# A change to a kernel

A Trainium2 kernel in raw Bass. Each change is traced through the code before it is run; then its result is given, and at the end why.

## The inputs

From the reference program:

~~~python
D_MODEL = 1024
BATCH = 1
SEQ = 256
DEPTH = 2
N_A_LAYERS = DEPTH // 2
N_B_LAYERS = DEPTH - N_A_LAYERS
A_HEADS = 16
A_HEAD_DIM = D_MODEL // A_HEADS
MOBA_BLOCK = 256
MOBA_TOPK = 3
MOBA_QCHUNK = 64
B_HEADS = 8
B_HEAD_DIM = D_MODEL // (2 * B_HEADS)
B_QBLOCK = 128
D_FF = 128 * (-(-8 * D_MODEL // (3 * 128)))
CONV_WIDTH = 3
ROPE_THETA = 500000.0
ROPE_FRACTION = 4
LN_EPS = 1e-5
SUBLN_EPS = 1e-5
DEEPNORM_ALPHA = (2 * DEPTH) ** 0.25
DEEPNORM_BETA = (8 * DEPTH) ** -0.25
kernel_name = "yoco_moba_diffattn_convffn_deepnorm"
_drawn_inputs = setup_inputs
def setup_inputs(seed: int = 0) -> dict:
    key = jax.random.key(seed)
    ks = jax.random.split(key, 16)
    D = D_MODEL
    f32 = jnp.float32
    nrm = lambda k, shape, s: jax.random.normal(k, shape, f32) * s
    x = jax.random.normal(ks[0], (BATCH, SEQ, D), f32)
    offsets = jax.random.randint(ks[1], (BATCH, 1), 0, 1024, dtype=jnp.int32)
    positions = offsets + jnp.arange(SEQ, dtype=jnp.int32)[None, :]
    qkv_scale = jnp.concatenate([jnp.ones((2 * D,), f32), jnp.full((D,), DEEPNORM_BETA, f32)])
    a_w_qkv = nrm(ks[2], (N_A_LAYERS, D, 3 * D), D ** -0.5) * qkv_scale
    a_w_o = nrm(ks[3], (N_A_LAYERS, D, D), D ** -0.5 * DEEPNORM_BETA)
    kv_scale = jnp.concatenate([jnp.ones((D,), f32), jnp.full((D,), DEEPNORM_BETA, f32)])
    w_kv_shared = nrm(ks[4], (D, 2 * D), D ** -0.5) * kv_scale
    b_w_q = nrm(ks[5], (N_B_LAYERS, D, D), D ** -0.5)
    b_w_o = nrm(ks[6], (N_B_LAYERS, D, D), D ** -0.5 * DEEPNORM_BETA)
    b_lambda = nrm(ks[7], (N_B_LAYERS, 4, B_HEAD_DIM), 0.1)
    b_subln_g = 1.0 + nrm(ks[8], (N_B_LAYERS, 2 * B_HEAD_DIM), 0.02)
    ln_g = 1.0 + nrm(ks[9], (DEPTH, 2, D), 0.02)
    ln_b = nrm(ks[10], (DEPTH, 2, D), 0.02)
    ffn_w_in = nrm(ks[11], (DEPTH, D, 2 * D_FF), D ** -0.5)
    ffn_conv_w = nrm(ks[12], (DEPTH, CONV_WIDTH, D_FF), CONV_WIDTH ** -0.5)
    ffn_conv_b = nrm(ks[13], (DEPTH, D_FF), 0.01)
    ffn_w_out = nrm(ks[14], (DEPTH, D_FF, D), D_FF ** -0.5 * DEEPNORM_BETA)
    return {"x": x, "positions": positions, "a_w_qkv": a_w_qkv, "a_w_o": a_w_o,
            "w_kv_shared": w_kv_shared, "b_w_q": b_w_q, "b_w_o": b_w_o,
            "b_lambda": b_lambda, "b_subln_g": b_subln_g, "ln_g": ln_g, "ln_b": ln_b,
            "ffn_w_in": ffn_w_in, "ffn_conv_w": ffn_conv_w, "ffn_conv_b": ffn_conv_b,
            "ffn_w_out": ffn_w_out}
def setup_inputs(seed=0):
    import zlib
    import numpy as np
    out = dict(_drawn_inputs(seed))
    spreads = {}
    factors = {'b_subln_g': 23.923, 'ffn_conv_b': 8.0}
    for name, (base, spread) in spreads.items():
        noise = np.random.default_rng([zlib.crc32(name.encode()), seed]).standard_normal(out[name].shape)
        drawn = base * np.exp(spread * noise) if base else spread * noise
        out[name] = __import__('jax').numpy.asarray(drawn.astype(out[name].dtype))
    for name, factor in factors.items():
        out[name] = (out[name] * factor).astype(out[name].dtype)
    return out
~~~

## The kernel

This version passes the check below. Parts that the changes do not touch are left out, as marked.

~~~python
import math
from contextlib import ExitStack
import concourse.bass as bass
import numpy as np
from concourse import mybir
F32 = mybir.dt.float32
F32R = mybir.dt.float32r
I32 = mybir.dt.int32
ALU = mybir.AluOpType
ACT = mybir.ActivationFunctionType
AX = mybir.AxisListType
P = 128
RAW_RING = 3
RING = 4
CHUNK = 2048
FIRST = 3
PIECES = 4
WARM_UP = (6, 2, 2)
X_ORDER = (0, 2, 1, 3)
MASKED = -1e30
SUM_EPS = 1e-5
ROPE_THETA = 500000.0
TWO_PI = 2.0 * math.pi
ROUND = 1.5 * 2.0 ** 23
def two_pi_pieces():
    rest, pieces = TWO_PI, []
    for _ in range(3):
        e = math.floor(math.log2(rest)) - 11
        piece = math.floor(rest / 2.0 ** e) * 2.0 ** e
        pieces.append(piece)
        rest -= piece
    return pieces
STEPS = {
# ... lines 34 to 56 left out
TURN_FILLS = ("qkT", "probT", "outT")
LANDING, FIRST_LANDING = 4.8, {3: 9.5, 4: 12.5, 5: 15.5}
HOP = 0.2
PATIENCE = {"split_hi": 7.0, "split_lo": 5.0, "drain": 1.0, "rope": 2.0, "out_hi": -1.5, "out_lo": -1.0}
def mixer_schedule(layer, first_chunk):
    A = layer == 0
    after = {}
    def add(step, *needs):
        after[step] = [n for n in needs if n in after]
# ... lines 66 to 85 left out
        for half in range(2):
# ... lines 87 to 136 left out
        for st in range(2):
# ... lines 138 to 189 left out
        engine, takes = STEPS[step[0]]
# ... lines 191 to 196 left out
        order[engine].append(step)
        if step[0] in TURN_FILLS:
            turn_bank_free = None
        elif step[0] in ("qkT_out", "probT_out") or not A and step[0] == "out_lo":
            turn_bank_free = end[step]
    return order
def yoco_trunk(nc, x, positions, a_w_qkv, a_w_o, w_kv_shared, b_w_q, b_w_o, b_lambda, b_subln_g,
               ln_g, ln_b, ffn_w_in, ffn_conv_w, ffn_conv_b, ffn_w_out, out):
    SEQ, D = x.shape[1], x.shape[2]
    LAYERS = ln_g.shape[0]
    DFF = ffn_w_out.shape[1]
    ST, KT = SEQ // P, D // P
    FT = DFF // P
    GROUPS = FT // 2
    HALF = D // 2
    ALPHA = (2 * LAYERS) ** 0.25
    SCALE = 64 ** -0.5
    LAMBDA_INIT = 0.8 - 0.6 * math.exp(-0.3 * (LAYERS // 2))
    ROT = 8
    assert (SEQ, D, LAYERS, FT % 2) == (256, 1024, 2, 0)
    QKV_CHUNKS, WO_CHUNKS = 12, 4
    LAYER_CHUNKS = QKV_CHUNKS + WO_CHUNKS + 3 * GROUPS
    CHUNKS = LAYERS * LAYER_CHUNKS
    MAPS = 16
    POOL_SPLITS = {}
    for layer in range(LAYERS):
        c = layer * LAYER_CHUNKS + QKV_CHUNKS + WO_CHUNKS
        POOL_SPLITS[2 * layer, 0] = ([(c + 1, 0)], [])
        c = (layer + 1) * LAYER_CHUNKS
        if layer + 1 < LAYERS:
            for st in range(ST):
                POOL_SPLITS[2 * layer + 1, st] = ([(c, 0), (c, 1), (c + 1, 1)] if st == 0 else [(c + 2, 0)], [])
    POOL_PARTS = [part for n in range(2 * LAYERS) for st in range(ST) for part in POOL_SPLITS.get((n, st), ([], []))[0]]
    POOL_CHUNKS = sorted({c for c, _ in POOL_PARTS})
    SHARED = LAYER_CHUNKS + 1
    BY_HALVES = [QKV_CHUNKS + WO_CHUNKS + 1, SHARED, LAYER_CHUNKS + QKV_CHUNKS + WO_CHUNKS + 1]
    def pool_count(c, half):
        return POOL_PARTS.index((c, half)) + 1
    def by_vector(c):
        return (c, 1) not in POOL_PARTS
    schedule = [mixer_schedule(layer, layer * LAYER_CHUNKS) for layer in range(LAYERS)]
    fills = [(layer,) + step for layer in range(LAYERS) for step in schedule[layer]["PE"]
             if step[0] in TURN_FILLS]
    fill_of = {fill: n for n, fill in enumerate(fills)}
    def ffn_chunk(layer, i, which):
        base = layer * LAYER_CHUNKS + QKV_CHUNKS + WO_CHUNKS
        if which == 2:
            return base + 3 * i + 2 if i == GROUPS - 1 else base + 3 * i + 4
        return base + 3 * i - 1 + which if i > 0 else base + which
    def up_of(peeled, tt):
        if peeled == "first":
            return wide[2 + tt][:, 0:SEQ]
        return up_bank[tt][:, 0:SEQ] if peeled == "last" else up_sum[:, tt, :]
    def gate_of(peeled, tt):
        if peeled == "first":
            return wide[2 + tt][:, SEQ:2 * SEQ]
        return gate_bank[tt][:, 0:SEQ] if peeled == "last" else gate_sum[:, tt, :]
    def x_position(n, f):
        return X_ORDER.index(f) if n == 0 else f
    def sums_before(t, layer):
        return 2 * (t - 2 * layer) - 2
    with ExitStack() as ctx:
        def sb(name, shape, dt=F32):
            return ctx.enter_context(nc.sbuf_tensor(name, shape, dt))
        def sem(name):
            return ctx.enter_context(nc.semaphore(name))
        raw = [sb(f"raw{s}", [P, CHUNK]) for s in range(RAW_RING)]
        w_hi = [sb(f"w_hi{s}", [P, CHUNK], F32R) for s in range(RING)]
        w_lo = [sb(f"w_lo{s}", [P, CHUNK], F32R) for s in range(RING)]
        xs = sb("xs", [P, ST, D])
# ... lines 267 to 273 left out
        oT_lo = sb("oT_lo", [P, KT, SEQ], F32R)
        hT_hi = [oT_hi[:, 2 * b:2 * b + 2, :] for b in range(2)]
        hT_lo = [oT_lo[:, 2 * b:2 * b + 2, :] for b in range(2)]
        masked = sb("masked", [P, 2, 3 * P])
        probs = sb("probs", [P, 4, 3 * P])
# ... lines 279 to 281 left out
        recips = sb("recips", [P, 4, ST])
        head_rows = sb("head_rows", [P, 2, SEQ])
        head_out = sb("head_out", [P, ST, P])
        squares = sb("squares", [P, ST, P])
        mean_sq = sb("mean_sq", [P, 2, ST])
        rms_inv = sb("rms_inv", [P, 2, ST])
        conv = headT[0][:, 0:2, :]
        gelu = headT[0][:, 2:4, :]
        hidden = headT[0][:, 4:6, :]
        up_sum = headT[1][:, 0:2, :]
        gate_sum = headT[1][:, 2:4, :]
        gain = sb("gain", [P, 2, D])
        shift = sb("shift", [P, 2, D])
        conv_rows = sb("conv_rows", [4 * FT, LAYERS, P])
        conv_cols = sb("conv_cols", [P, LAYERS, 4 * FT])
        stats = sb("stats", [P, ST, 2, 6])
        moments = sb("moments", [P, ST, 2])
        var_eps = sb("var_eps", [P, ST])
        std_inv = sb("std_inv", [P, ST])
        minus_half = sb("minus_half", [P, ST])
        ident = sb("ident", [P, P])
        causal = sb("causal", [P, 3 * P])
        zeros = sb("zeros", [P, 4 * P], F32R)
        pos_i = sb("pos_i", [P, ST], I32)
        pos_f = sb("pos_f", [P, ST])
        freq = sb("freq", [P, ROT])
        angle = sb("angle", [P, ST, ROT])
        turns = sb("turns", [P, ST, ROT])
        whole = sb("whole", [P, ST, ROT])
        small = sb("small", [P, ST, ROT])
        sines = sb("sines", [P, 2, ST, ROT])
# ... lines 313 to 325 left out
        def bank(name):
            return ctx.enter_context(nc.psum_tensor(name, [P, 512], F32))
        wide = [bank(f"wide{b}") for b in range(4)]
# ... lines 329 to 334 left out
        hi_done, lo_done, chunk_used = sem("hi_done"), sem("lo_done"), sem("chunk_used")
        x_in = [sem(f"x_in{f}") for f in range(2 * ST)]
        pos_in, small_in, norm_in, out_stored = sem("pos_in"), sem("small_in"), sem("norm_in"), sem("out_stored")
# ... lines 338 to 340 left out
        pool_step, dve_step = sem("pool_step"), sem("dve_step")
# ... lines 342 to 350 left out
        y_done, var_done, std_done, norm_x_done = sem("y_done"), sem("var_done"), sem("std_done"), sem("norm_x_done")
        up0_done, gate0_done = sem("up0_done"), sem("gate0_done")
        stats_done, head_rows_done, zeros_done = sem("stats_done"), sem("head_rows_done"), sem("zeros_done")
# ... lines 354 to 364 left out
        def _(sp):
            def load_x(f):
                st, half = divmod(f, 2)
                cols = slice(half * HALF, (half + 1) * HALF)
                sp.dma_start(xs[:, st, cols], x[0, st * P:(st + 1) * P, cols]).then_inc(x_in[f], 16)
            def load_small():
                sp.dma_start(lam_in[:, :, :], bass.AP(tensor=b_lambda.tensor, offset=b_lambda.offset,
                                                          ap=[[0, P], [64, 4], [1, 64]])
                               ).then_inc(small_in, 16)
                sp.dma_start(sub_g[:, :], b_subln_g[0].rearrange("(p o) -> p o", o=1)).then_inc(small_in, 16)
                for layer in range(LAYERS):
                    sp.dma_start(conv_rows[0:3 * FT, layer, :],
                                   ffn_conv_w[layer].rearrange("t (j p) -> (t j) p", p=P)).then_inc(small_in, 16)
                    sp.dma_start(conv_rows[3 * FT:4 * FT, layer, :],
                                   ffn_conv_b[layer].rearrange("(j p) -> j p", p=P)).then_inc(small_in, 16)
            load_x(0)
            def load(c, dst, src):
                if c >= RAW_RING and not by_vector(c - RAW_RING):
                    sp.wait_ge(pool_lo_done, pool_count(c - RAW_RING, 1))
                    if c - RAW_RING == SHARED:
                        sp.wait_ge(shared_lo_done, 1)
                elif c >= RAW_RING:
                    sp.wait_ge(lo_done, c - RAW_RING + 1)
                slot = c % RAW_RING
                sp.dma_start(dst(raw[slot][:, :]), src).then_inc(raw_in[slot], 16)
            for layer in range(LAYERS):
                base = layer * LAYER_CHUNKS
# ... lines 392 to 424 left out
                def load_in(i, which):
                    load(ffn_chunk(layer, i, which),
                         lambda r: r.rearrange("p (k n) -> p k n", k=KT),
                         w_in[:, :, bass.ds(which * DFF + i * 2 * P, 2 * P)])
                def load_out(i):
                    load(ffn_chunk(layer, i, 2),
                         lambda r: r.rearrange("p (k n) -> p k n", k=2), w_out[:, bass.ds(2 * i, 2), :])
                load_in(0, 0)
                load_in(0, 1)
                def load_group(i):
                    load_in(i, 0)
                    load_in(i, 1)
                    load_out(i - 1)
                load_group(1)
                for i in range(2, GROUPS):
                    load_group(i)
                load_out(GROUPS - 1)
            for st in range(ST):
                for half in range(2):
                    cols = slice(half * HALF, (half + 1) * HALF)
                    sp.wait_ge(norm_x_done, 4 * (2 * LAYERS - 1) + 2 * st + half + 1)
                    sp.dma_start(out[0, st * P:(st + 1) * P, cols], xs[:, st, cols]).then_inc(out_stored, 16)
            sp.wait_ge(out_stored, 16 * 2 * ST)
        @block.gpsimd
        def _(pool):
            nc.gpsimd.memset(ident[:, :], 0.0).then_inc(pool_step, 1)
            pool.wait_ge(pool_step, 1)
            nc.gpsimd.affine_select(ident[:, :], ident[:, :], pattern=[[-1, P]], compare_op=ALU.not_equal,
                                    fill=1.0, base=0, channel_multiplier=1).then_inc(consts_done, 1)
            for r in range(ROT):
                inv = 1.0 / np.float32(ROPE_THETA) ** np.float32(r * 2.0 / (2 * ROT))
                nc.gpsimd.memset(freq[:, r:r + 1], float(np.float32(inv)))
            n_links = [1]
            def pool_link(ins):
                n_links[0] += 1
                ins.then_inc(pool_step, 1)
                pool.wait_ge(pool_step, n_links[0])
            pool.wait_ge(pos_in, 16 * ST)
            pool_link(nc.gpsimd.tensor_copy(pos_f[:, :], pos_i[:, :]))
            for st in range(ST):
                last = nc.gpsimd.tensor_scalar(angle[:, st, :], freq[:, :], pos_f[:, st:st + 1], None, ALU.mult)
            pool_link(last)
            pieces = two_pi_pieces()
            pool_link(nc.gpsimd.memset(small[:, :, :], 0.0))
            for times in (4096.0, 1.0):
# ... lines 470 to 492 left out
            def pool_split_lo(c, half):
                if half == 0 and c in BY_HALVES:
                    pool.wait_ge(half_hi_done, BY_HALVES.index(c) + 1)
                else:
                    pool.wait_ge(hi_done, c + 1)
                part = slice(half * CHUNK // 2, (half + 1) * CHUNK // 2)
                nc.gpsimd.tensor_tensor(w_lo[c % RING][:, part], raw[c % RAW_RING][:, part],
                                        w_hi[c % RING][:, part].bitcast(F32), ALU.subtract).then_inc(pool_lo_done, 1)
            pool.wait_ge(lo_done, FIRST)
            for n in range(2 * LAYERS):
                if n % 2 == 0:
                    pool.wait_ge(*((norm_x_done, 4 * n) if n else (proj_drained, 6)))
                    for tile, src in ((gain, ln_g), (shift, ln_b)):
                        pool.dma_start(tile[:, :, :], bass.AP(tensor=src.tensor, offset=src.offset + n * D,
# ... lines 507 to 512 left out
                for st in range(ST):
# ... lines 514 to 519 left out
                    if (n, st) == (2 * LAYERS - 1, 0):
                        for half in range(2):
                            cols = slice(half * HALF, (half + 1) * HALF)
                            pool.wait_ge(scaled_done, half + 1)
                            nc.gpsimd.tensor_tensor(xs[:, 0, cols], xs[:, 0, cols], shift[:, n % 2, cols],
                                                    ALU.add).then_inc(norm_x_done, 1)
                    for c, half in after:
                        pool_split_lo(c, half)
        @block.scalar
        def _(act):
# ... lines 530 to 532 left out
            def split_hi(c, half=None):
                if c >= CHUNKS:
                    return
                part = slice(0, CHUNK) if half is None else slice(half * CHUNK // 2, (half + 1) * CHUNK // 2)
                act.wait_ge(raw_in[c % RAW_RING], 16 * (c // RAW_RING + 1))
                if c >= RING:
                    act.wait_ge(chunk_used, c - RING + 1)
                ins = nc.scalar.activation(w_hi[c % RING][:, part], raw[c % RAW_RING][:, part], ACT.Copy)
                if half != 0:
                    ins.then_inc(hi_done, 1)
                elif c in BY_HALVES:
                    ins.then_inc(half_hi_done, 1)
            def xT_hi_part(n, fills=range(4)):
                for f in fills:
                    act.wait_ge(xT_filled, 4 * n + x_position(n, f) + 1)
                    st, half = divmod(f, 2)
                    nc.scalar.activation(xT_hi[:, 4 * half:4 * half + 4, st * P:(st + 1) * P],
                                         side[f][:, :].rearrange("p (k q) -> p k q", k=4),
                                         ACT.Copy).then_inc(xhi_done, 1)
            def first_piece(c, q):
                if c == 0:
                    act.wait_ge(piece_in[q] if q < PIECES - 1 else raw_in[c], 16)
                else:
                    act.wait_ge(first_in[c] if q < PIECES // 2 else raw_in[c], 16)
                part = slice(q * CHUNK // PIECES, (q + 1) * CHUNK // PIECES)
                nc.scalar.activation(w_hi[c][:, part], raw[c][:, part], ACT.Copy).then_inc(
                    hi_pieces if q < PIECES - 1 else hi_done, 1)
            for c in range(FIRST):
# ... lines 561 to 569 left out
            for layer in range(LAYERS):
                base = layer * LAYER_CHUNKS
                for kind, m, *rest in schedule[layer]["ACT"]:
                    if kind == "split_hi":
                        split_hi(m, rest[0])
                    elif kind == "drain":
                        g, mat = divmod(m, 3)
                        act.wait_ge(chunk_used, base + 2 * m + 2)
                        if mat < 2 and (layer, g) != (0, 0):
                            before = (layer, "qkT", m - 3, 1) if g else (layer - 1, "qkT", m + 3, 1)
                            act.wait_ge(turn_filled, fill_of[before] + 1)
                        for st in range(ST):
                            dst = rows[mat][:, st, :] if mat < 2 else v_rows[:, st, g * HALF:(g + 1) * HALF]
                            nc.scalar.activation(dst, wide[2 * (m % 2) + st][:, :], ACT.Copy).then_inc(proj_drained, 1)
                    elif kind == "qkT_out":
                        (g, mat), f = divmod(m, 3), rest[0]
# ... lines 586 to 629 left out
                    elif kind == "out_hi" and layer == 0:
                        act.wait_ge(pv_done, 2 * m + 2)
                        nc.scalar.activation(oT_hi[:, m, :], out_bank[:, 0:SEQ], ACT.Copy).then_inc(ohi_done, 1)
                    elif kind == "out_hi":
                        act.wait_ge(turn_filled, fill_of[(1, "outT", m)] + 1)
# ... lines 635 to 641 left out
                def ffn_group(i, peeled):
                    t = GROUPS * layer + i
                    cu, cg = ffn_chunk(layer, i, 0), ffn_chunk(layer, i, 1)
                    first = peeled == "first"
                    if first:
                        for st in range(ST):
                            act.wait_ge(*((tokens_done, layer + 1) if st == 0 else (chunk_used, cg + 1)))
                            nc.scalar.activation(token_rows[:, st, :], wide[st][:, :], ACT.Copy).then_inc(tokens_out, 1)
                            split_hi((cu, cg)[st] + RING)
                    for tt in range(2):
                        if first:
                            act.wait_ge(first_done, 2 * layer + tt + 1)
                        elif peeled != "last":
                            act.wait_ge(up_summed, sums_before(t, layer) + tt + 1)
                        elif tt == 0:
                            act.wait_ge(up0_done, t - layer)
                        else:
                            act.wait_ge(chunk_used, cu + 1)
                        nc.scalar.activation(conv[:, tt, :], up_of(peeled, tt), ACT.Identity,
                                             scale=conv_cols[:, layer, bass.ds(2 * FT + 2 * i + tt, 1)],
                                             bias=conv_cols[:, layer, bass.ds(3 * FT + 2 * i + tt, 1)]
                                             ).then_inc(tap_done, 1)
                    if peeled == "last":
                        split_hi(cu + RING, 0)
                    for tt in range(2):
                        act.wait_ge(conv_done, 2 * t + tt + 1)
                        if t > 0:
                            act.wait_ge(hidden_done, 2 * t + tt - 1)
                        nc.scalar.activation(gelu[:, tt, :], conv[:, tt, :], ACT.Gelu_apprx_tanh).then_inc(gelu_done, 1)
                    if peeled == "last":
                        split_hi(cu + RING, 1)
                    elif not first:
                        split_hi(cu + RING)
                        split_hi(cg + RING)
                    into = hT_hi[1 if peeled == "last" else 0]
                    for tt in range(2):
                        act.wait_ge(hidden_done, 2 * t + tt + 1)
                        if tt == 0 and peeled in ("second", "middle"):
                            act.wait_ge(chunk_used, cg + 2)
                        nc.scalar.activation(into[:, tt, :], hidden[:, tt, :], ACT.Copy).then_inc(hhi_done, 1)
                    if peeled == "last":
                        split_hi(cg + RING, 0)
                        split_hi(cg + RING, 1)
                    if peeled in ("second", "middle"):
                        split_hi(cg + 1 + RING)
# ... lines 687 to 696 left out
                else:
                    act.wait_ge(gained_done, 1)
                    act.wait_ge(std_done, ST * (2 * LAYERS - 1) + 1)
                    for half in range(2):
                        cols = slice(half * HALF, (half + 1) * HALF)
# ... lines 702 to 704 left out
        def _(dve):
            steps = {"n": 0}
            def link(ins):
                steps["n"] += 1
                ins.then_inc(dve_step, 1)
                dve.wait_ge(dve_step, steps["n"])
            def split_lo(c, half=None):
                if c >= CHUNKS or not by_vector(c):
                    return
                part = slice(0, CHUNK) if half is None else slice(half * CHUNK // 2, (half + 1) * CHUNK // 2)
                dve.wait_ge(hi_done, c + 1)
                count = 1
                if c in POOL_CHUNKS and half == 1:
                    dve.wait_ge(pool_lo_done, pool_count(c, 0))
                if not by_vector(c - 1):
                    dve.wait_ge(pool_lo_done, pool_count(c - 1, 1))
                    count = 2 if by_vector(c - 2) else 3
                ins = nc.vector.tensor_tensor(w_lo[c % RING][:, part], raw[c % RAW_RING][:, part],
                                              w_hi[c % RING][:, part].bitcast(F32), ALU.subtract)
                if half != 0:
                    ins.then_inc(lo_done, count)
            def split_shared_lo():
                part = slice(0, CHUNK // 2)
                dve.wait_ge(half_hi_done, BY_HALVES.index(SHARED) + 1)
                nc.vector.tensor_tensor(w_lo[SHARED % RING][:, part], raw[SHARED % RAW_RING][:, part],
                                        w_hi[SHARED % RING][:, part].bitcast(F32), ALU.subtract).then_inc(shared_lo_done, 1)
            def xT_lo_part(n, fills):
                for f in fills:
                    dve.wait_ge(xhi_done, 4 * n + x_position(n, f) + 1)
                    st, half = divmod(f, 2)
                    part = (slice(None), slice(4 * half, 4 * half + 4), slice(st * P, (st + 1) * P))
                    nc.vector.tensor_tensor(xT_lo[part], side[f][:, :].rearrange("p (k q) -> p k q", k=4),
                                            xT_hi[part].bitcast(F32), ALU.subtract).then_inc(xlo_done, 1)
            def residual(n, st, half):
                add_residual(n, st, half)
                statistics(st, half)
            def statistics(st, half):
                nc.vector.bn_stats(stats[:, st, half, :], xs[:, st, half * HALF:(half + 1) * HALF]).then_inc(stats_done, 1)
            def add_residual(n, st, half):
                part = xs[:, st, half * HALF:(half + 1) * HALF]
                if (st, half) == (1, 1):
                    dve.wait_ge(chunk_used, (n // 2) * LAYER_CHUNKS + (QKV_CHUNKS + WO_CHUNKS if n % 2 == 0
                                                                       else LAYER_CHUNKS))
                else:
                    dve.wait_ge(y_done, 3 * n + 2 * st + half + 1)
                link(nc.vector.scalar_tensor_tensor(part, part, ALPHA, wide[2 * st + half][:, :], ALU.mult, ALU.add))
            def layer_norm(n, st):
                dve.wait_ge(stats_done, 4 * n + 2 * st + 2)
                link(nc.vector.bn_aggr(moments[:, st, :], stats[:, st, :, :].rearrange("p a b -> p (a b)")))
                nc.vector.tensor_scalar(var_eps[:, st:st + 1], moments[:, st, 1:2], SUM_EPS, None,
                                        ALU.add).then_inc(var_done, 1)
                if st == 0:
                    dve.wait_ge(norm_in, 32 * (n // 2 + 1))
                for half in range(2):
                    cols = slice(half * HALF, (half + 1) * HALF)
                    last = nc.vector.scalar_tensor_tensor(xs[:, st, cols], xs[:, st, cols], moments[:, st, 0:1],
                                                          gain[:, n % 2, cols], ALU.subtract, ALU.mult)
                if (n, st) == (2 * LAYERS - 1, 0):
                    last.then_inc(gained_done, 1)
                    return
                link(last)
                dve.wait_ge(std_done, ST * n + st + 1)
                for half in range(2):
                    cols = slice(half * HALF, (half + 1) * HALF)
                    nc.vector.scalar_tensor_tensor(xs[:, st, cols], xs[:, st, cols], std_inv[:, st:st + 1],
                                                   shift[:, n % 2, cols], ALU.mult, ALU.add).then_inc(norm_x_done, 1)
            nc.vector.memset(zeros[:, :].bitcast(F32), 0.0).then_inc(zeros_done, 1)
            def first_piece(c, q):
                dve.wait_ge(*((hi_pieces, (PIECES - 1) * c + q + 1) if q < PIECES - 1 else (hi_done, c + 1)))
                part = slice(q * CHUNK // PIECES, (q + 1) * CHUNK // PIECES)
                nc.vector.tensor_tensor(w_lo[c][:, part], raw[c][:, part], w_hi[c][:, part].bitcast(F32),
                                        ALU.subtract).then_inc(lo_pieces if q < PIECES - 1 else lo_done, 1)
            for c in range(FIRST):
                for q in range(PIECES):
                    if c == 0 and q < 2:
                        xT_lo_part(0, X_ORDER[q:q + 1])
                    elif c == 1 and q == 0:
                        xT_lo_part(0, X_ORDER[2:4])
                    first_piece(c, q)
            dve.wait_ge(sines_done, 1)
            link(nc.vector.tensor_tensor(small[:, :, :], sines[:, 1], sines[:, 1], ALU.mult))
            for h in range(2):
                nc.vector.tensor_scalar(cos2[:, :, h * ROT:(h + 1) * ROT], small[:, :, :], -2.0, 1.0, ALU.mult, ALU.add)
                last = nc.vector.tensor_scalar(sin2[:, :, h * ROT:(h + 1) * ROT], sines[:, 0], 2.0 * h - 1.0, None,
                                               ALU.mult)
            link(last)
            dve.wait_ge(consts_done, 3)
            for layer in range(LAYERS):
                base = layer * LAYER_CHUNKS
                for kind, m, *rest in schedule[layer]["DVE"]:
# ... lines 795 to 800 left out
                            def over_heads(table, a, b):
                                return table[:, st, a:b].unsqueeze(1).broadcast_to([P, KT, b - a])
# ... lines 803 to 831 left out
                    elif kind == "norm":
# ... lines 833 to 846 left out
                        nc.vector.scalar_tensor_tensor(eps_sq[:, m % 4, :], sums[:, a, :], SUM_EPS, sums[:, a, :],
                                                       ALU.mult, ALU.mult).then_inc(eps_done, 1)
                    elif kind == "mean":
                        dve.wait_ge(squares_done, m + 1)
                        dve.wait_ge(eps_done, m + 1)
                        nc.vector.scalar_tensor_tensor(mean_sq[:, m % 2, :], mean_sq[:, m % 2, :], 1.0 / P,
                                                       eps_sq[:, m % 4, :], ALU.mult, ALU.add).then_inc(mean_sq_done, 1)
                    elif kind == "subln":
                        dve.wait_ge(rms_done, m + 1)
# ... lines 856 to 884 left out
                def ffn_group(i, peeled):
                    t = GROUPS * layer + i
                    cu, cg = ffn_chunk(layer, i, 0), ffn_chunk(layer, i, 1)
                    first = peeled == "first"
                    if first:
                        split_lo(cu + RING)
                        split_lo(cg + RING)
                    summed = peeled in ("second", "middle")
                    def add_parts(tt, total, bank, ready, done):
                        dve.wait_ge(*ready[tt])
                        nc.vector.tensor_reduce(total[:, tt, :], bank[tt][:, :].rearrange("p (a q) -> p q a", a=2),
                                                AX.X, ALU.add).then_inc(done, 1)
                    for tt in range(2):
                        up = up_of(peeled, tt)
                        if summed:
                            add_parts(tt, up_sum, up_bank, ((up0_done, t - layer), (chunk_used, cu + 1)), up_summed)
                        dve.wait_ge(tap_done, 2 * t + tt + 1)
                        link(nc.vector.scalar_tensor_tensor(conv[:, tt, 1:SEQ], up[:, 0:SEQ - 1],
                                                            conv_cols[:, layer, bass.ds(FT + 2 * i + tt, 1)],
                                                            conv[:, tt, 1:SEQ], ALU.mult, ALU.add))
                        nc.vector.scalar_tensor_tensor(conv[:, tt, 2:SEQ], up[:, 0:SEQ - 2],
                                                       conv_cols[:, layer, bass.ds(2 * i + tt, 1)],
                                                       conv[:, tt, 2:SEQ], ALU.mult, ALU.add).then_inc(conv_done, 1)
                    b = 1 if peeled == "last" else 0
                    def make_hidden(tt):
                        dve.wait_ge(gelu_done, 2 * t + tt + 1)
                        if first:
                            dve.wait_ge(first_done, 2 * layer + tt + 1)
                        elif summed:
                            dve.wait_ge(gate_summed, sums_before(t, layer) + tt + 1)
                        elif tt == 0:
                            dve.wait_ge(gate0_done, t - layer)
                        else:
                            dve.wait_ge(chunk_used, cg + 1)
                        if t > 0:
                            dve.wait_ge(hhi_done, 2 * t + tt - 1)
                        nc.vector.tensor_tensor(hidden[:, tt, :], gelu[:, tt, :], gate_of(peeled, tt),
                                                ALU.mult).then_inc(hidden_done, 1)
                    def make_h_lo(tt):
                        dve.wait_ge(hhi_done, 2 * t + tt + 1)
                        nc.vector.tensor_tensor(hT_lo[b][:, tt, :], hidden[:, tt, :], hT_hi[b][:, tt, :].bitcast(F32),
                                                ALU.subtract).then_inc(hlo_done, 1)
                    if not first:
                        split_lo(cu + RING)
                    if summed:
                        for tt in range(2):
                            add_parts(tt, gate_sum, gate_bank, ((gate0_done, t - layer), (chunk_used, cg + 1)),
                                      gate_summed)
                    for tt in range(2):
                        make_hidden(tt)
                    if peeled in ("second", "middle"):
                        split_lo(cg + RING)
                    for tt in range(2):
                        make_h_lo(tt)
                    if peeled in ("second", "middle"):
                        split_lo(cg + 1 + RING)
                    elif peeled == "last" and cg + RING == SHARED:
                        split_shared_lo()
                ffn_group(0, "first")
                if layer == 0:
                    dve.wait_ge(small_in, 16 * 6)
                    link(nc.vector.tensor_tensor(lam_prod[:, :, :], lam_in[:, :, :].rearrange("p (a b) d -> p a b d", b=2)[:, :, 0, :],
                                                 lam_in[:, :, :].rearrange("p (a b) d -> p a b d", b=2)[:, :, 1, :], ALU.mult))
                    nc.vector.tensor_reduce(lam_dot[:, :], lam_prod[:, :, :], AX.X, ALU.add).then_inc(lam_dot_done, 1)
                    nc.vector.tensor_scalar(sub_gain[:, :], sub_g[:, :], 1.0 - LAMBDA_INIT, None, ALU.mult)
                ffn_group(1, "second")
                for i in range(2, GROUPS - 1):
                    ffn_group(i, "middle")
                ffn_group(GROUPS - 1, "last")
                n, c = 2 * layer + 1, base + LAYER_CHUNKS
                residual(n, 0, 0)
                residual(n, 0, 1)
                layer_norm(n, 0)
                add_residual(n, 1, 0)
                if layer + 1 < LAYERS:
                    xT_lo_part(n + 1, (0,))
                statistics(1, 0)
                if layer + 1 < LAYERS:
                    xT_lo_part(n + 1, (1,))
                residual(n, 1, 1)
                layer_norm(n, 1)
                if layer + 1 < LAYERS:
                    split_lo(c + 2, 1)
                    xT_lo_part(n + 1, (2, 3))
                    split_lo(c + 3)
        @block.tensor
        def _(pe):
            def product(dst, a_hi, a_lo, b_hi, b_lo, start, stop):
                nc.tensor.matmul(dst, a_hi, b_hi, start=start, stop=False, skip_group_check=True)
                nc.tensor.matmul(dst, a_hi, b_lo, start=False, stop=False, skip_group_check=True)
                return nc.tensor.matmul(dst, a_lo, b_hi, start=False, stop=stop, skip_group_check=True)
            def x_transposes(n, fills=range(4)):
                for f in fills:
                    st, half = divmod(f, 2)
                    if n == 0:
                        pe.wait_ge(x_in[f], 16)
                        pe.wait_ge(consts_done, 1)
                    else:
                        pe.wait_ge(norm_x_done, 4 * (n - 1) + f + 1)
                    for k in range(4):
                        last = nc.tensor.transpose(side[f][:, k * P:(k + 1) * P],
                                                   xs[:, st, (4 * half + k) * P:(4 * half + k + 1) * P], ident[:, :])
                    last.then_inc(xT_filled, 1)
            pe.wait_ge(zeros_done, 1)
# ... lines 989 to 993 left out
            for layer in range(LAYERS):
                base = layer * LAYER_CHUNKS
                for kind, m, *rest in schedule[layer]["PE"]:
                    j = MAPS * layer + m
                    if kind == "proj":
# ... lines 999 to 1024 left out
                        if kt % 4 == 3 and st == 1:
                            last.then_inc(chunk_used, 1)
                    elif kind == "qkT":
                        cg, f = m, rest[0]
# ... lines 1029 to 1070 left out
                    elif kind == "pv":
# ... lines 1072 to 1075 left out
                        if layer == 0:
# ... lines 1077 to 1085 left out
                            for h in range(2):
                                col = 64 * (m - 1 + h)
                                nc.tensor.matmul(part[h][:, P:SEQ], v_rows[:, 1, col:col + 64], probsT[:, h, SEQ:3 * P],
                                                 start=False, stop=True).then_inc(pv_done, 1)
                        else:
                            pT = probsT[:, m % 2, :]
# ... lines 1092 to 1106 left out
                    elif kind == "wo":
# ... lines 1108 to 1124 left out
                        if st == 1 and half == 1 and kt % 2 == 1:
                            last.then_inc(chunk_used, 1)
                        elif kt == KT - 1:
                            last.then_inc(y_done, 1)
                cu, cg = ffn_chunk(layer, 0, 0), ffn_chunk(layer, 0, 1)
                for st in range(ST):
                    for n, c in enumerate((cu, cg)):
# ... lines 1132 to 1145 left out
                        if st == 1:
                            last.then_inc(chunk_used, 1)
                        elif n == 1:
                            last.then_inc(tokens_done, 1)
                def features(banks, slot, free, done0, together, between=None):
                    for tt in range(2):
                        if free is not None:
                            pe.wait_ge(*free[tt])
                        parts = banks[tt][:, :].rearrange("p (a q) -> p a q", a=2)
                        for kt in range(KT):
                            cols = slice(kt * 2 * P + tt * P, kt * 2 * P + (tt + 1) * P)
                            if together:
                                nc.tensor.matmul(parts, w_hi[slot][:, cols], xT[:, :, kt, :], start=kt == 0,
                                                 stop=False, skip_group_check=True)
                                last = nc.tensor.matmul(parts[:, 1, :], w_lo[slot][:, cols], xT_hi[:, kt, :],
                                                        start=False, stop=kt == KT - 1, skip_group_check=True)
                            else:
                                last = product(parts[:, 0, :], w_hi[slot][:, cols], w_lo[slot][:, cols],
                                               xT_hi[:, kt, :], xT_lo[:, kt, :], kt == 0, kt == KT - 1)
                        last.then_inc(done0 if tt == 0 else chunk_used, 1)
                        if tt == 0 and between:
                            between()
                def first_group_transposes():
                    pe.wait_ge(tokens_out, ST * (layer + 1))
                    for tt in range(2):
                        for which in range(2):
                            for st in range(ST):
                                col = (2 * which + tt) * P
                                last = nc.tensor.transpose(wide[2 + tt][:, which * SEQ + st * P:which * SEQ + (st + 1) * P],
                                                           token_rows[:, st, col:col + P], ident[:, :])
                        last.then_inc(first_done, 1)
                def first_group_left():
                    pe.wait_ge(conv_done, 2 * GROUPS * layer + 2)
                    pe.wait_ge(hidden_done, 2 * GROUPS * layer + 2)
                def second_product(slot, b, st, half, start=False, stop=False):
                    rs = slice(st * P, (st + 1) * P)
                    for tt in range(2):
                        cols = slice((2 * tt + half) * HALF, (2 * tt + half + 1) * HALF)
                        last = product(wide[2 * st + half][:, :], hT_hi[b][:, tt, rs], hT_lo[b][:, tt, rs],
                                       w_hi[slot][:, cols], w_lo[slot][:, cols], start and tt == 0, stop and tt == 1)
                    return last
                def second_ready(i):
                    pe.wait_ge(lo_done, ffn_chunk(layer, i, 2) + 1)
                    pe.wait_ge(hlo_done, 2 * (GROUPS * layer + i) + 2)
                def ffn_group(i, peeled):
                    t = GROUPS * layer + i
                    second = peeled == "second"
                    pe.wait_ge(lo_done, ffn_chunk(layer, i, 0) + 1)
                    features(up_bank, ffn_chunk(layer, i, 0) % RING,
                             None if second else [(up_summed, sums_before(t, layer) - 1 + tt) for tt in range(2)],
                             up0_done, peeled != "last", first_group_transposes if second else None)
                    pe.wait_ge(lo_done, ffn_chunk(layer, i, 1) + 1)
                    features(gate_bank, ffn_chunk(layer, i, 1) % RING,
                             None if second else [(gate_summed, sums_before(t, layer) - 1 + tt) for tt in range(2)],
                             gate0_done, peeled != "last")
                    if second:
                        first_group_left()
                    if peeled != "last":
                        second_ready(i - 1)
                        for st in range(ST):
                            for half in range(2):
                                last = second_product(ffn_chunk(layer, i - 1, 2) % RING, 0, st, half, start=second)
                        last.then_inc(chunk_used, 1)
                ffn_group(1, "second")
                for i in range(2, GROUPS - 1):
                    ffn_group(i, "middle")
                ffn_group(GROUPS - 1, "last")
                tail = [(GROUPS - 2, 1, 0), (GROUPS - 2, 1, 1), (GROUPS - 1, 1, 0), (GROUPS - 1, 1, 1)]
                if layer + 1 == LAYERS:
                    tail = [tail[n] for n in (0, 2, 1, 3)]
                for i, st, half in [(GROUPS - 2, 0, 0), (GROUPS - 2, 0, 1), (GROUPS - 1, 0, 0), (GROUPS - 1, 0, 1)] + tail:
                    if (st, half) == (0, 0):
                        second_ready(i)
                    final = i == GROUPS - 1
                    if layer + 1 < LAYERS and (i, st, half) == (GROUPS - 1, 1, 1):
                        x_transposes(2 * layer + 2, (0,))
                    last = second_product(ffn_chunk(layer, i, 2) % RING, int(final), st, half, stop=final)
                    if (st, half) == (1, 1):
                        last.then_inc(chunk_used, 1)
                    elif final:
                        last.then_inc(y_done, 1)
_INS = ["x", "positions", "a_w_qkv", "a_w_o", "w_kv_shared", "b_w_q", "b_w_o", "b_lambda", "b_subln_g", "ln_g",
        "ln_b", "ffn_w_in", "ffn_conv_w", "ffn_conv_b", "ffn_w_out"]
def kernel(**inputs):
    from concourse import bacc
    from concourse.bass_utils import run_bass_kernel_spmd
    nc = bacc.Bacc("TRN2", target_bir_lowering=False, num_devices=1)
    arrays, args = {}, []
    for name in _INS:
        a = np.ascontiguousarray(inputs[name])
        arrays[f"in_{name}"] = a
        args.append(nc.dram_tensor(f"in_{name}", a.shape, mybir.dt.from_np(a.dtype), kind="ExternalInput").ap())
    shape = inputs["x"].shape
    args.append(nc.dram_tensor("out_0", shape, F32, kind="ExternalOutput").ap())
    yoco_trunk(nc, *args)
    r = run_bass_kernel_spmd(nc, [arrays], core_ids=[0])
    return r.results[0]["out_0"]
~~~

## The check

Each version is built for the chip and then run in the instruction-level simulator with its race detector on. The run must end, and the outputs must be finite and agree with the reference within bounds. A version can fail by a data race, a semaphore race, a deadlock, NaN or inf, wrong values, a read of memory that it has not written, or a refusal by the build. The simulator fills memory that was never written with NaN and refuses most reads of bytes that still belong to an earlier tile. The race detector takes semaphore waits and drains, with what follows from them, as order. Queue order serves between TensorE's matmuls and transposes, except in the row-tile case below; on another engine it does not order a compute instruction's write after an earlier compute instruction's read, whatever the distance. It also counts as data races, when nothing orders them, two engines on one PSUM bank and 32-partition quadrant, reads included; two matmuls from different row tiles of one tiling mode into one bank and quadrant; and two Pool instructions in which different Q7 cores both read or both write the same 16 partitions, the cores being counted from each operand's start partition. A wait on an engine's compute instruction covers its earlier compute instructions. Most reads of SBUF or PSUM bytes last written under another tensor's name are refused, padding included.

## Change 1, to the kernel above

~~~diff
--- before.py
+++ after.py
@@ -209,6 +209,7 @@
     FT = DFF // P
     GROUPS = FT // 2
     HALF = D // 2
+    QUARTER = D // 4
     ALPHA = (2 * LAYERS) ** 0.25
     SCALE = 64 ** -0.5
     LAMBDA_INIT = 0.8 - 0.6 * math.exp(-0.3 * (LAYERS // 2))
@@ -230,6 +231,8 @@
     POOL_CHUNKS = sorted({c for c, _ in POOL_PARTS})
     SHARED = LAYER_CHUNKS + 1
     BY_HALVES = [QKV_CHUNKS + WO_CHUNKS + 1, SHARED, LAYER_CHUNKS + QKV_CHUNKS + WO_CHUNKS + 1]
+    OUT_HALVES = [slice(0, HALF), slice(HALF, D)]
+    OUT_PARTS = [slice(0, HALF), slice(HALF, HALF + QUARTER), slice(HALF + QUARTER, D)]
     def pool_count(c, half):
         return POOL_PARTS.index((c, half)) + 1
     def by_vector(c):
@@ -294,7 +297,7 @@
         shift = sb("shift", [P, 2, D])
         conv_rows = sb("conv_rows", [4 * FT, LAYERS, P])
         conv_cols = sb("conv_cols", [P, LAYERS, 4 * FT])
-        stats = sb("stats", [P, ST, 2, 6])
+        stats = sb("stats", [P, ST, 4, 6])
         moments = sb("moments", [P, ST, 2])
         var_eps = sb("var_eps", [P, ST])
         std_inv = sb("std_inv", [P, ST])
@@ -440,11 +443,10 @@
                     load_group(i)
                 load_out(GROUPS - 1)
             for st in range(ST):
-                for half in range(2):
-                    cols = slice(half * HALF, (half + 1) * HALF)
-                    sp.wait_ge(norm_x_done, 4 * (2 * LAYERS - 1) + 2 * st + half + 1)
+                for part, cols in enumerate(OUT_HALVES if st == 0 else OUT_PARTS):
+                    sp.wait_ge(norm_x_done, 4 * (2 * LAYERS - 1) + 2 * st + part + 1)
                     sp.dma_start(out[0, st * P:(st + 1) * P, cols], xs[:, st, cols]).then_inc(out_stored, 16)
-            sp.wait_ge(out_stored, 16 * 2 * ST)
+            sp.wait_ge(out_stored, 16 * 5)
         @block.gpsimd
         def _(pool):
             nc.gpsimd.memset(ident[:, :], 0.0).then_inc(pool_step, 1)
@@ -740,6 +742,16 @@
                 statistics(st, half)
             def statistics(st, half):
                 nc.vector.bn_stats(stats[:, st, half, :], xs[:, st, half * HALF:(half + 1) * HALF]).then_inc(stats_done, 1)
+            def quarter_statistics(st, q):
+                nc.vector.bn_stats(stats[:, st, q, :], xs[:, st, q * QUARTER:(q + 1) * QUARTER]).then_inc(stats_done, 1)
+            def last_half(n):
+                part, rest = xs[:, 1, HALF:D], xs[:, 1, 3 * QUARTER:D]
+                dve.wait_ge(y_done, 3 * n + 4)
+                link(nc.vector.scalar_tensor_tensor(part, part, ALPHA, wide[3][:, :], ALU.mult, ALU.add))
+                quarter_statistics(1, 2)
+                dve.wait_ge(chunk_used, CHUNKS)
+                link(nc.vector.tensor_tensor(rest, rest, wide[0][:, 0:QUARTER], ALU.add))
+                quarter_statistics(1, 3)
             def add_residual(n, st, half):
                 part = xs[:, st, half * HALF:(half + 1) * HALF]
                 if (st, half) == (1, 1):
@@ -749,8 +761,10 @@
                     dve.wait_ge(y_done, 3 * n + 2 * st + half + 1)
                 link(nc.vector.scalar_tensor_tensor(part, part, ALPHA, wide[2 * st + half][:, :], ALU.mult, ALU.add))
             def layer_norm(n, st):
-                dve.wait_ge(stats_done, 4 * n + 2 * st + 2)
-                link(nc.vector.bn_aggr(moments[:, st, :], stats[:, st, :, :].rearrange("p a b -> p (a b)")))
+                final = (n, st) == (2 * LAYERS - 1, 1)
+                pieces = 4 if final else 2
+                dve.wait_ge(stats_done, 4 * n + 2 * st + pieces)
+                link(nc.vector.bn_aggr(moments[:, st, :], stats[:, st, 0:pieces, :].rearrange("p a b -> p (a b)")))
                 nc.vector.tensor_scalar(var_eps[:, st:st + 1], moments[:, st, 1:2], SUM_EPS, None,
                                         ALU.add).then_inc(var_done, 1)
                 if st == 0:
@@ -764,8 +778,7 @@
                     return
                 link(last)
                 dve.wait_ge(std_done, ST * n + st + 1)
-                for half in range(2):
-                    cols = slice(half * HALF, (half + 1) * HALF)
+                for cols in OUT_PARTS if final else OUT_HALVES:
                     nc.vector.scalar_tensor_tensor(xs[:, st, cols], xs[:, st, cols], std_inv[:, st:st + 1],
                                                    shift[:, n % 2, cols], ALU.mult, ALU.add).then_inc(norm_x_done, 1)
             nc.vector.memset(zeros[:, :].bitcast(F32), 0.0).then_inc(zeros_done, 1)
@@ -958,10 +971,13 @@
                 add_residual(n, 1, 0)
                 if layer + 1 < LAYERS:
                     xT_lo_part(n + 1, (0,))
-                statistics(1, 0)
-                if layer + 1 < LAYERS:
+                    statistics(1, 0)
                     xT_lo_part(n + 1, (1,))
-                residual(n, 1, 1)
+                    residual(n, 1, 1)
+                else:
+                    for q in range(2):
+                        quarter_statistics(1, q)
+                    last_half(n)
                 layer_norm(n, 1)
                 if layer + 1 < LAYERS:
                     split_lo(c + 2, 1)
@@ -1210,20 +1226,37 @@
                 for i in range(2, GROUPS - 1):
                     ffn_group(i, "middle")
                 ffn_group(GROUPS - 1, "last")
-                tail = [(GROUPS - 2, 1, 0), (GROUPS - 2, 1, 1), (GROUPS - 1, 1, 0), (GROUPS - 1, 1, 1)]
-                if layer + 1 == LAYERS:
-                    tail = [tail[n] for n in (0, 2, 1, 3)]
-                for i, st, half in [(GROUPS - 2, 0, 0), (GROUPS - 2, 0, 1), (GROUPS - 1, 0, 0), (GROUPS - 1, 0, 1)] + tail:
+                halves = [(i, 0, half) for i in (GROUPS - 2, GROUPS - 1) for half in range(2)]
+                if layer + 1 < LAYERS:
+                    halves += [(i, 1, half) for i in (GROUPS - 2, GROUPS - 1) for half in range(2)]
+                else:
+                    halves += [(i, 1, 0) for i in (GROUPS - 2, GROUPS - 1)]
+                for i, st, half in halves:
                     if (st, half) == (0, 0):
                         second_ready(i)
                     final = i == GROUPS - 1
-                    if layer + 1 < LAYERS and (i, st, half) == (GROUPS - 1, 1, 1):
+                    if (i, st, half) == (GROUPS - 1, 1, 1):
                         x_transposes(2 * layer + 2, (0,))
                     last = second_product(ffn_chunk(layer, i, 2) % RING, int(final), st, half, stop=final)
                     if (st, half) == (1, 1):
                         last.then_inc(chunk_used, 1)
                     elif final:
                         last.then_inc(y_done, 1)
+                if layer + 1 == LAYERS:
+                    pe.wait_ge(stats_done, 4 * (2 * LAYERS - 1) + 1)
+                    for q in range(2):
+                        dst = wide[3][:, 0:QUARTER] if q == 0 else wide[0][:, 0:QUARTER]
+                        for i in (GROUPS - 2, GROUPS - 1):
+                            slot, b = ffn_chunk(layer, i, 2) % RING, int(i == GROUPS - 1)
+                            for tt in range(2):
+                                cols = slice((2 * tt + 1) * HALF + q * QUARTER, (2 * tt + 1) * HALF + (q + 1) * QUARTER)
+                                last = product(dst, hT_hi[b][:, tt, P:SEQ], hT_lo[b][:, tt, P:SEQ], w_hi[slot][:, cols],
+                                               w_lo[slot][:, cols], q == 1 and (i, tt) == (GROUPS - 2, 0),
+                                               i == GROUPS - 1 and tt == 1)
+                            if q == 1:
+                                last.then_inc(chunk_used, 1)
+                            elif i == GROUPS - 1:
+                                last.then_inc(y_done, 1)
 _INS = ["x", "positions", "a_w_qkv", "a_w_o", "w_kv_shared", "b_w_q", "b_w_o", "b_lambda", "b_subln_g", "ln_g",
         "ln_b", "ffn_w_in", "ffn_conv_w", "ffn_conv_b", "ffn_w_out"]
 def kernel(**inputs):
~~~

### Trace

1. Hunks in order.
 - Name `QUARTER` = 256; slice lists `OUT_HALVES` and `OUT_PARTS` (0:512, 512:768, 768:1024).
 - `stats` grows to `[P, ST, 4, 6]`.
 - SP output loop: two stores for st 0, three for st 1; final wait on `out_stored` is `16 * 5`.
 - DVE: new `quarter_statistics` and `last_half`, touching xs, stats, wide[3], wide[0], `y_done`, `chunk_used`, `stats_done`.
 - `layer_norm`: 2 or 4 pieces; final writes over `OUT_PARTS` or `OUT_HALVES`.
 - DVE tail of the FFN: layer 1 takes the quarter path.
 - PE tail: the `halves` list, then for layer 1 a `stats_done` wait and a q loop over wide[3] and wide[0].

2. Space and shape of `stats`. It goes from 96 to 192 bytes per partition, so growth is tiny and no total is formed. `statistics` writes slots 0 and 1. `layer_norm` reads `stats[:, st, 0:pieces, :]`, which is contiguous at 12 or 24 floats. For (3, 1), slots 0, 1 come from `quarter_statistics(1, q)` and slots 2, 3 from `last_half`. All four are written before `bn_aggr`. Each covers 256 elements, so the four pieces have equal weight. Slots 2 and 3 of st 0 are never read.

3. `stats_done` counts. Each n < 3 gives 4 increments, so 12 before n = 3. Then (0,0) gives 13, (0,1) gives 14, q0 and q1 give 15 and 16, `last_half` gives 17 and 18. `layer_norm(3, 0)` waits 12 + 0 + 2 = 14. `layer_norm(3, 1)` waits 12 + 2 + 4 = 18. For n = 2, st 1 the wait is 8 + 2 + 2 = 12, as before. DVE alone increments it in the printed lines.

4. PE tail, layer 0. `halves` is (G-2,0,0), (G-2,0,1), (G-1,0,0), (G-1,0,1), (G-2,1,0), (G-2,1,1), (G-1,1,0), (G-1,1,1). That is the old order. `x_transposes(2, (0,))` still precedes the last item. For layer 1 no item has (1,1), so dropping `layer + 1 < LAYERS` from the condition cannot call `x_transposes(4)`.

5. PE tail, layer 1. The list ends with (G-2,1,0), (G-1,1,0). `y_done` enters at 9 and rises to 10, 11, 12 from (G-1,0,0), (G-1,0,1), (G-1,1,0). In the q loop, q = 0 and i = G-1 gives 13. `last_half` waits `3 * n + 4` = 13. `add_residual(3, 1, 0)` waits 9 + 2 + 0 + 1 = 12. Both match the intended products.

6. `chunk_used`. Formerly the two (1,1) items gave the last two increments. Now q = 1 gives one for i = G-2 and one for i = G-1, reaching CHUNKS. DVE waits CHUNKS, met only by the last product. Could a weight split need the moved increments? `split_hi` returns for c >= CHUNKS, so its highest wait is CHUNKS - RING, already reached. No later load overwrites slots of chunks CHUNKS-2 and CHUNKS-1, and no later group overwrites hT.

7. Values of the last half. Old columns were `(2 * tt + 1) * HALF` for 512. The new slices for tt = 0 are 512:768 and 768:1024, for tt = 1 are 1536:1792 and 1792:2048. That is the same weight set, cut in two. q = 0 adds groups G-2 and G-1 into wide[3][:, 0:256]. wide[3][:, 256:512] keeps groups 0 to G-3, and their last two contributions go to wide[0][:, 0:256]. `last_half` computes `part * ALPHA + wide[3]` over 512 columns, then adds wide[0] to columns 768:1024. ALPHA is applied once and no contribution is missing or doubled.

8. Written bits. q = 0 passes start False, so it accumulates where earlier groups set the bits. q = 1 passes start True only at (G-2, 0), on wide[0]. The Trainium skill's PSUM page states that such a matmul clears bits over its whole 2 KiB bank and written quadrants. Does that harm another open group? wide[0] held only st 0 half 0, already complete, and wide[0][:, 256:512] is not used afterwards. wide[3] is another bank. The next 11 matmuls on wide[0] carry start False and add to set bits.

9. wide[3][:, 256:512] is read without its own stop. Is that partial sum readable? The PSUM page says stop has no effect on hardware and a synchronised read in mid-group is allowed. In `features` with `together`, the half `parts[:, 0, :]` also never gets stop while `add_parts` reads it; the stop lands on the other half of that bank. This has the same form, since q = 0 stops on columns 0:256.

10. wide[0] reuse: is the DVE read finished? `residual(3, 0, 0)` reads wide[0] in `link(...)`, waits for it, and only then issues `bn_stats` with `stats_done` = 13. PE waits `4 * (2 * LAYERS - 1) + 1` = 13. The write is ordered after the read. Deadlock? Count 13 needs `y_done` 10, which PE issued before this wait, and DVE's preceding work needs only earlier PE products.

11. Bank conflicts while the q loop runs. DVE may read wide[1] for (0,1) or wide[2] for (1,0); PE writes wide[3], then wide[0]. DVE reads wide[3] after `y_done` 13, when PE writes only wide[0]. DVE reads wide[0] after CHUNKS. No ACT read of wide[0] follows the layer's `token_rows` drains, which `first_group_transposes` awaited through `tokens_out`. All pairs are disjoint or awaited.

12. DVE SBUF order. `add_residual(3, 1, 0)` is linked before q0 and q1 read xs. `last_half` links its first write before the third statistic. Its second write covers 768:1024 while that statistic reads 512:768. The add is linked before the fourth. The gain products write xs in place after wait 18, which covers all four statistics reads. `link(last)` then completes both gain products before the three final writes, and those are mutually disjoint. `tensor_tensor` with one SBUF and one PSUM input is legal.

13. Output. `norm_x_done` enters n = 3 at 12. Pool adds 13 and 14 for st 0; DVE adds 15, 16, 17. SP waits 13, 14 and then 15, 16, 17, each for the same slice of `OUT_PARTS`. Could DVE's increments stand in for Pool's? DVE first waits `std_done` 8. The instruction producing it is in left-out lines, but the Pool adds close the st 0 trip and the change does not touch that loop. SP issues 2 + 3 = 5 stores, so 80 is the full total. The slices cover all 1024 columns.

14. The count checks close, as do the accesses. The riskiest new access is the starting matmul into wide[0] while DVE works through the residual; `pe.wait_ge(stats_done, 4 * (2 * LAYERS - 1) + 1)` closes it, because that statistic follows the linked read. The next is the un-stopped upper half of wide[3], which has an equal in `features`. The forecast is a pass, with small doubt for left-out lines.

Verdict before the run: it passes the check (chance of passing: 92 in 100).

### Result

The version passed the check. It also gave the right result on a Trainium2 chip.

## Why change 1 passed

A near version failed with a data race:

~~~text
PsumBankConflict: PSUM bank conflict (core 0): DVE READ(wide3) and the earlier PE WRITE(wide3) both use PSUM bank 3, partitions 0-31, and nothing orders them: the earlier instruction is PE instruction #3208 and engine DVE is only synchronized with PE instructions through #3196.
Prior Instruction I-6710 :  PE Matmult out=[dt.float32@wide3_set+256:[[512, 128], [1, 256]]] in=[dt.float32r@w_hi1_set+1792:[[2048, 128], [1, 256]], dt.float32r@oT_lo_set+896:[[2048, 128], [1, 128]]] start_tensor_calc=False stop_tensor_calc=True tile_size=(128, 128) tile_position=(0, 0)  update:S[chunk_used]++1
[cut]
~~~

From that version to this one (the hunks that bear on the fault; 2 others are left out):

~~~diff
--- before.py
+++ after.py
@@ -745,10 +745,12 @@
             def quarter_statistics(st, q):
                 nc.vector.bn_stats(stats[:, st, q, :], xs[:, st, q * QUARTER:(q + 1) * QUARTER]).then_inc(stats_done, 1)
-            def last_quarter(n, q):
-                cols = slice(q * QUARTER, (q + 1) * QUARTER)
-                dve.wait_ge(*((y_done, 3 * n + 4) if q == 2 else (chunk_used, CHUNKS)))
-                link(nc.vector.scalar_tensor_tensor(xs[:, 1, cols], xs[:, 1, cols], ALPHA,
-                                                    wide[3][:, (q - 2) * QUARTER:(q - 1) * QUARTER], ALU.mult, ALU.add))
-                quarter_statistics(1, q)
+            def last_half(n):
+                part, rest = xs[:, 1, HALF:D], xs[:, 1, 3 * QUARTER:D]
+                dve.wait_ge(y_done, 3 * n + 4)
+                link(nc.vector.scalar_tensor_tensor(part, part, ALPHA, wide[3][:, :], ALU.mult, ALU.add))
+                quarter_statistics(1, 2)
+                dve.wait_ge(chunk_used, CHUNKS)
+                link(nc.vector.tensor_tensor(rest, rest, wide[0][:, 0:QUARTER], ALU.add))
+                quarter_statistics(1, 3)
             def add_residual(n, st, half):
                 part = xs[:, st, half * HALF:(half + 1) * HALF]
@@ -1243,8 +1244,14 @@
                         last.then_inc(y_done, 1)
                 if layer + 1 == LAYERS:
+                    pe.wait_ge(stats_done, 4 * (2 * LAYERS - 1) + 1)
                     for q in range(2):
+                        dst = wide[3][:, 0:QUARTER] if q == 0 else wide[0][:, 0:QUARTER]
                         for i in (GROUPS - 2, GROUPS - 1):
-                            last = second_product(ffn_chunk(layer, i, 2) % RING, int(i == GROUPS - 1), 1, 1,
-                                                  stop=i == GROUPS - 1, lo=q * QUARTER, hi=(q + 1) * QUARTER)
+                            slot, b = ffn_chunk(layer, i, 2) % RING, int(i == GROUPS - 1)
+                            for tt in range(2):
+                                cols = slice((2 * tt + 1) * HALF + q * QUARTER, (2 * tt + 1) * HALF + (q + 1) * QUARTER)
+                                last = product(dst, hT_hi[b][:, tt, P:SEQ], hT_lo[b][:, tt, P:SEQ], w_hi[slot][:, cols],
+                                               w_lo[slot][:, cols], q == 1 and (i, tt) == (GROUPS - 2, 0),
+                                               i == GROUPS - 1 and tt == 1)
                             if q == 1:
                                 last.then_inc(chunk_used, 1)
~~~

The easiest place to break is the overlap between DVE's residual for the last half and PE's remaining matmuls. After `y_done` 13, DVE reads all of `wide[3][:, :]`, while PE goes on with q = 1. `dst = wide[3][:, 0:QUARTER] if q == 0 else wide[0][:, 0:QUARTER]` sends those matmuls to another bank, and DVE reads `wide[0]` only after `dve.wait_ge(chunk_used, CHUNKS)`.

The near version kept q = 1 in `wide[3]`, through `second_product` with `lo=q * QUARTER, hi=(q + 1) * QUARTER`. Its message names PE #3208, the write at `wide3_set+256` carrying `chunk_used`, with DVE synchronized only through #3196. The gap is 12 matmuls: 2 groups × 2 `tt` × 3 per `product`, exactly q = 1. The DVE read is thus likely `last_quarter` at q = 2, after `y_done` 13, on other columns of the same bank. The deciding rule, in the message and in the Trainium skill's PSUM page, is that two engines conflict by bank and 32-partition quadrant, not by address.

Reusing `wide[0]` needs its old sum consumed. `pe.wait_ge(stats_done, 4 * (2 * LAYERS - 1) + 1)` waits for 13, which follows the linked read in `residual(n, 0, 0)`. The upper half of `wide[3]` then holds groups 0 to GROUPS - 3, and the `tensor_tensor` adds the rest from `wide[0]`.

The trace in hindsight. The forecast was right. Steps 10 and 11 decided it: `stats_done` 13 guards the reuse of `wide[0]`, and after `y_done` 13 PE no longer writes `wide[3]`. Step 7 closed the values and step 8 the written bits. 

Steps 3, 5 and 13 rest partly on left-out lines, which might hold further increments of `stats_done`, `y_done` and `norm_x_done`, and which hold the Pool work behind `std_done` 8. The passing run settles for the simulator that these totals fit, and that reading the upper half of `wide[3]` without its own stop, step 9's question, is accepted. The chip run also gave the right result.

To carry over. When a PSUM accumulation is split by columns so that another engine can start early, check whether the remaining matmuls still write the bank being read; disjoint columns do not separate them. If they move to a reused bank, check that a wait covers its last reader and that the first matmul there starts afresh.
